# Two modulated layers: gated recurrence with pooling, then cached rotary attention

A Trainium2 kernel in Tile, and a series of changes to it. Each change is traced through the code, then its result is given.

The kernel keeps activations transposed, in three token tiles of 512, 512 and 256 columns and eight 128-row blocks, and splits each projection operand into a high and a low `F32R` part so that three PE matmuls per block build one fp32 sum in PSUM. Phase A does the first layer's projections, recurrence and pooling; `mid_phase` does its output projection, the residual, the second norm and the second layer's gate; the later phases do attention and the last projection. The `Issue` class decides the code order at build time: generators run as tasks by priority when a clock, advanced by `mm` and `transpose` and, when no fill can go on, moved to the next task's time, passes their yielded delay, and `proj_fill` steps fill the time between. `tc.manual_schedule` keeps that code order on the engines it names, while Tile may reorder the others. Tile also sets all semaphores and gives each tag's slots, for example two `ht`, three `acc` and two `bc` in the middle phase.

## The inputs

The reference program's inputs, by name, type and shape:

~~~text
x_prompt: float32 [1, 256, 1024]
x_sample: float32 [1, 1024, 1024]
c: float32 [1, 1024]
state_hgrn: float32 [1, 1, 2, 4, 128, 128]
cache_k: float32 [1, 1, 512, 2, 128]
cache_v: float32 [1, 1, 512, 2, 128]
c_ctx: float32 [1024]
ada_w: float32 [2, 1024, 3072]
ada_b: float32 [2, 3072]
norm_pre: float32 [2, 1024]
norm_post: float32 [2, 1024]
rec_w_in: float32 [1, 1024, 3584]
rec_lb_logits: float32 [1, 2, 512]
rec_head_norm: float32 [1, 128]
pool_w: float32 [1, 4, 128, 128]
pool_scale: float32 [1, 512]
rec_w_out: float32 [1, 1024, 1024]
att_w_in: float32 [1, 1024, 2560]
att_q_norm: float32 [1, 128]
att_k_norm: float32 [1, 128]
att_w_out: float32 [1, 1024, 1024]
~~~

## The kernel

This version passes the check below. Parts that the changes do not touch are left out, as marked.

~~~python
from contextlib import ExitStack
import concourse.bass as bass
import concourse.tile as tile
from concourse import mybir
from concourse._compat import with_exitstack
F32 = mybir.dt.float32
F32R = mybir.dt.float32r
I32 = mybir.dt.int32
U8 = mybir.dt.uint8
AF = mybir.ActivationFunctionType
ALU = mybir.AluOpType
AX = mybir.AxisListType
PSUM = bass.MemoryType.PSUM
DRAM = bass.MemoryType.DRAM
P = 128
D = 1024
KC = D // P
LAT = 1024
CTX = 256
TILES = ((0, 512), (512, 512), (1024, 256))
EPS = 1e-6
F_MIN = 1e-6
WINDOWS = (2, 4, 8, 16)
HEADS = 4
LEVELS = (1, 2, 4, 8, 16, 32, 64)
QHEADS = 8
HD = 128
PAST = 512
SCALE = HD ** -0.5
WPRI = 3000
CAT_US = 2.0
CAT_D = 6.0
RES_US = 1.5
MID_PB = 5
MID_P0 = 5
MID_A2 = 4
MID_PRI = 300
FPRI2 = 2000
POST_US = 3.2
FIN_ORDER = (((0,), range(8)), ((1, 2), range(3)), ((1,), range(3, 8)), ((2,), range(3, 8)))
WXB = 10
FPRI = 300
KD_US = 5.0
ROPE_US = 14.0
LEV_US = 7.0
MOD_US = 6.0
RSQRT_SEED = float(0x5F3759DF)
@with_exitstack
def kernel_body(
    ctx: ExitStack,
    tc: tile.TileContext,
    xT, cT, ada, ada_b, npre, npost, w0, lb, hnorm, pool_w, pool_s, w0o,
    w1q, w1g, w1o, qn, kn, ck, cv, st, ident_d, masks_d, rope_c, rope_s, edge_d,
    yT, nst, nk, nv,
):
    nc = tc.nc
    V, A, G, T = nc.vector, nc.scalar, nc.gpsimd, nc.tensor
    dma = nc.sync.dma_start
    cp = ctx.enter_context(tc.tile_pool(name="cp", bufs=1))
    dp = ctx.enter_context(tc.tile_pool(name="dp", bufs=1, space=DRAM))
    def const(name, src, shape):
        t = cp.tile(shape, F32, tag=name, name=name)
        dma(t, src)
        return t
# ... lines 65 to 70 left out
    def later(name, src, shape):
        t = cp.tile(shape, F32, tag=name, name=name)
        late_consts.append((t, src))
        return t
    post = later("post", npost, [P, 2, KC])
    hn = later("hn", hnorm, [P, 1])
    ps_t = later("ps_t", pool_s, [P, 4])
    inv_d = cp.tile([P, 1], F32, tag="inv_d", name="inv_d")
    V.memset(inv_d, 1.0 / D)
    one_c = cp.tile([P, 1], F32, tag="one_c", name="one_c")
    V.memset(one_c, 1.0)
    inv_h = cp.tile([P, 1], F32, tag="inv_h", name="inv_h")
    V.memset(inv_h, 1.0 / P)
    sil_c = cp.tile([P, KC, 2], F32, tag="sil_c", name="sil_c")
    A.activation(sil_c, c_raw, AF.Sigmoid)
    V.tensor_tensor(sil_c, sil_c, c_raw, op=ALU.mult)
    lo_b = cp.tile([P, 8], F32, tag="lo_b", name="lo_b")
    one_lo = cp.tile([P, 8], F32, tag="one_lo", name="one_lo")
    def lower_bounds():
        e = cp.tile([P, 8], F32, tag="lb_e", name="lb_e")
        r = cp.tile([P, 8], F32, tag="lb_r", name="lb_r")
# ... lines 92 to 98 left out
    mod = [cp.tile([P, 24, 2], F32, tag=f"mod{l}", name=f"mod{l}") for l in range(2)]
    a_pre = [cp.tile([P, KC, 2], F32, tag=f"apre{l}", name=f"apre{l}") for l in range(2)]
    g_post = [cp.tile([P, KC, 2], F32, tag=f"gpost{l}", name=f"gpost{l}") for l in range(2)]
    cat_d = [
        [[dp.tile([P, n], F32, tag=f"cat{l}_{k}_{i}", name=f"cat{l}_{k}_{i}") for i, (_, n) in enumerate(TILES)]
         for k in range(KC)] for l in range(2)
    ]
    x1_d = [[dp.tile([P, n], F32, tag=f"x1_{k}_{i}", name=f"x1_{k}_{i}") for i, (_, n) in enumerate(TILES)] for k in range(KC)]
    g_d = [[dp.tile([P, n], F32, tag=f"g_{k}_{i}", name=f"g_{k}_{i}") for i, (_, n) in enumerate(TILES)] for k in range(KC)]
    q_d = [[dp.tile([P, n], F32, tag=f"q_{k}_{i}", name=f"q_{k}_{i}") for i, (_, n) in enumerate(TILES)] for k in range(KC)]
    small = ctx.enter_context(tc.tile_pool(name="small", bufs=3))
    def rsqrt_cols(src, n, scale):
        v = small.tile([P, 16], F32, tag="rs_v", name="rs_v")[:, :n]
        V.tensor_scalar(v, src, scale, EPS, op0=ALU.mult, op1=ALU.add)
        i = small.tile([P, 16], I32, tag="rs_i", name="rs_i")[:, :n]
        t = small.tile([P, 16], F32, tag="rs_t", name="rs_t")[:, :n]
        y = small.tile([P, 16], F32, tag="rs_y", name="rs_y", bufs=4)[:, :n]
        V.tensor_scalar(i, v.bitcast(I32), 1, None, op0=ALU.logical_shift_right)
        V.tensor_scalar(y.bitcast(I32), i, -1.0, RSQRT_SEED, op0=ALU.mult, op1=ALU.add)
        for _ in range(3):
            V.tensor_tensor(t, y, y, op=ALU.mult)
            V.scalar_tensor_tensor(t, t, -0.5, v, op0=ALU.mult, op1=ALU.mult)
            V.scalar_tensor_tensor(y, t, 1.5, y, op0=ALU.add, op1=ALU.mult)
        return y
    def channel_rstd(sq, n, inv, ps_sm, ps_bc, bc_tag):
        nch = n // P
        pc = ps_sm.tile([P, 16], F32, tag="sm", name="pc")[:, :nch]
        for c in range(nch):
            T.matmul(pc[:, c : c + 1], sq[:, c * P : (c + 1) * P], inv, start=True, stop=True)
        y = rsqrt_cols(pc, nch, 1.0)
        return row_bcast(y, nch, ps_bc, bc_tag)
    def row_bcast(cols, nch, ps_bc, bc_tag):
        pb = ps_bc.tile([P, 512], F32, tag=bc_tag, name="pb")
        for c in range(nch):
            T.matmul(pb[:, c * P : (c + 1) * P], cols[:, c : c + 1].to_broadcast([P, P]), ident, start=True, stop=True)
        return pb
    def mod_bias(l, jb, pm):
        V.tensor_tensor(
            mod[l][:, 4 * jb : 4 * jb + 4, :], pm,
            adab[:, l, 4 * jb : 4 * jb + 4].unsqueeze(2).to_broadcast([P, 4, 2]), op=ALU.add)
    def ada_tile(l, jb, k, pool, tag, bufs):
        raw = pool.tile([P, 512], F32, tag=tag, name="ada_raw", bufs=bufs)
        dma(raw, ada[l, k * P : (k + 1) * P, jb * 512 : (jb + 1) * 512])
        return raw
    def mod_block_pe(l, jb, raws, pool, ps_big, big_tag, ps_sm):
        pr = ps_big.tile([P, 512], F32, tag=big_tag, name="mod_row")[:2]
        for k in range(KC):
            T.matmul(pr, sil_c[:, k, :], raws(k), start=(k == 0), stop=(k == KC - 1))
        row = pool.tile([2, 512], F32, tag="mrow", name="mrow")
        A.copy(row, pr)
        pm = ps_sm.tile([P, 16], F32, tag="sm", name="pm")[:, :8].rearrange("p (j s) -> p j s", s=2)
# ... lines 150 to 172 left out
    def mod_cols(l, jb, acc, ps_sm):
        pm = ps_sm.tile([P, 16], F32, tag="sm", name="pm")[:, :8].rearrange("p (j s) -> p j s", s=2)
        for j in range(4):
            for s in range(2):
                T.matmul(pm[:, j, s : s + 1], acc[s][:, j * P : (j + 1) * P], one_c, start=True, stop=True)
        mod_bias(l, jb, pm)
    def mod_pre(l, kb):
        k = slice(4 * kb, 4 * kb + 4)
        V.scalar_tensor_tensor(
            a_pre[l][:, k, :], mod[l][:, KC + 4 * kb : KC + 4 * kb + 4, :], 1.0,
            pre[:, l, k].unsqueeze(2).to_broadcast([P, 4, 2]), op0=ALU.add, op1=ALU.mult)
    def mod_post(l):
        V.tensor_tensor(
            g_post[l], mod[l][:, 2 * KC :, :], post[:, l, :].unsqueeze(2).to_broadcast([P, KC, 2]), op=ALU.mult)
    def seq_of(i):
        return 0 if i < 2 else 1
    def prenorm_stats(l, i, xs, tp, ps_sm, ps_bc, bc_tag):
        n = TILES[i][1]
        acc = tp.tile([P, 512], F32, tag="acc", name="acc")[:, :n]
        for k in range(KC):
            if k == 0:
                A.activation(acc, xs[k], AF.Square)
            else:
                sq = tp.tile([P, 512], F32, tag="sq", name="sq")[:, :n]
# ... lines 197 to 199 left out
    def prenorm_apply(l, i, xs, pb, hh, hl, tp, ks=range(KC)):
        n = TILES[i][1]
        s = seq_of(i)
        for k in ks:
            t = tp.tile([P, 512], F32, tag="ht", name="ht")[:, :n]
# ... lines 205 to 207 left out
    def alloc_h(pool, l, lazy=False):
        def high_slot(i, k, dtype=F32R):
            return pool.tile([P, TILES[i][1]], dtype, tag=f"hh{i}_{k}", name=f"hh{l}_{i}_{k}")
        hh = [[None if lazy else high_slot(i, k) for k in range(KC)] for i in range(len(TILES))]
        hl = [[None] * KC for _ in TILES]
        def low_slot(i, k, dtype):
            return pool.tile([P, TILES[i][1]], dtype, tag=f"hl{i}_{k}", name=f"hl{l}_{i}_{k}")
        return hh, hl, low_slot, high_slot
    wp = ctx.enter_context(tc.tile_pool(name="wp", bufs=1))
    def raw_w(src, name="w_raw"):
        raw = wp.tile([P, 512], F32, tag="wr", name=name, bufs=3)
        dma(raw, src)
        return raw
    def w_pair():
        return [wp.tile([P, 512], F32R, tag="wx", name=n, bufs=WXB) for n in ("w_hi", "w_lo")]
# ... lines 223 to 230 left out
    hp0_cm = tc.tile_pool(name="hp0", bufs=1)
    hp0 = hp0_cm.__enter__()
    hh, hl, low0, _ = alloc_h(hp0, 0)
    class Issue:
        def __init__(self):
            self.clock = 0.0
            self.tasks = []
            self.fills = []
        def spend(self, us):
            self.clock += us
        def spawn(self, prio, gen, delay=0.0):
            self.tasks.append([self.clock + delay, prio, gen])
        def run(self):
            while self.tasks or self.fills:
                best = None
                for t in self.tasks:
                    ok = t[0]() if callable(t[0]) else t[0] <= self.clock
                    if ok and (best is None or t[1] < best[1]):
                        best = t
                if best is not None:
                    r = next(best[2], None)
                    if r is None:
                        self.tasks.remove(best)
                    else:
                        best[0] = r if callable(r) else self.clock + r
                    continue
                r = "end"
                while self.fills and r == "end":
                    r = next(self.fills[0], "end")
                    if r == "end":
                        self.fills.pop(0)
                if r == "end" or r == "blocked":
                    later = [t[0] for t in self.tasks if not callable(t[0]) and t[0] > self.clock]
                    if later:
                        self.clock = min(later)
                    elif self.tasks or self.fills:
                        assert r == "end" and not self.tasks, "no task can go on"
    def mm(out, lhsT, rhs, start, stop):
        T.matmul(out, lhsT, rhs, start=start, stop=stop)
        n = 1
        for x in out.shape[1:]:
            n *= x
        iss.spend(max(n, 256) / 2370.0 if lhsT.dtype == F32R else max(n, 128) / 600.0)
    def transpose(out, src):
        T.transpose(out, src, ident)
        iss.spend(0.11)
    def load_w(src, pri=WPRI, **kw):
        wh, wl = [], []
        for half in range(2):
            with tc.high_priority(offset=pri):
                raw = raw_w(src[:, half * 512 : (half + 1) * 512])
                hi, lo = split_w(raw, **kw)
            wh += [hi[:, k * P : (k + 1) * P] for k in range(4)]
            wl += [lo[:, k * P : (k + 1) * P] for k in range(4)]
        return wh, wl
    def proj_fill(pool, name, i, w, rh, rl, done):
        n = TILES[i][1]
        ps = pool.tile([P, 512], F32, tag="pj", name=name)[:, :n]
        for k in range(KC):
            mm(ps, w[0][k], rh[k], k == 0, False)
            mm(ps, w[0][k], rl[k], False, False)
            mm(ps, w[1][k], rh[k], False, k == KC - 1)
            if k < KC - 1:
                yield 0
        done(ps)
        yield 0
    def chunk_fills(chunks, load, first=None):
        w = first[0] if first else load(chunks[0][0])
        for j, (src, cond, tiles) in enumerate(chunks):
            while not cond():
                yield "blocked"
            nxt = load(chunks[j + 1][0]) if j + 1 < len(chunks) else None
            for make in tiles:
                yield from make(w)
            w = nxt
    iss = Issue()
    ch, cl = [[[None] * KC for _ in TILES] for _ in range(2)]
    def cat_split(i, k, raw, lo_eng):
        n = TILES[i][1]
        ch[i][k] = hp0.tile([P, n], F32R, tag=f"hh{i}_{k}", name=f"ch{i}_{k}")
        cl[i][k] = hp0.tile([P, n], F32R, tag=f"hl{i}_{k}", name=f"cl{i}_{k}")
        A.copy(ch[i][k], raw)
        lo_eng.tensor_tensor(cl[i][k], raw, ch[i][k].bitcast(F32), op=ALU.subtract)
    cat_raw, w_mid = [], []
    def phase_a(es):
        ent = es.enter_context
        rp = ent(tc.tile_pool(name="ra", bufs=1, reuse_waits="tile"))
        pj = ent(tc.tile_pool(name="a_pj", bufs=3, space=PSUM, reuse_waits="tile"))
        lv = ent(tc.tile_pool(name="a_lv", bufs=2, space=PSUM, reuse_waits="tile"))
        ms = ent(tc.tile_pool(name="a_ms", bufs=2, space=PSUM, reuse_waits="tile"))
        sm = ent(tc.tile_pool(name="a_sm", bufs=1, space=PSUM, reuse_waits="tile"))
        pw_t = rp.tile([P, 4, P], F32, tag="pw", name="pw_t")
        edge = rp.tile([P, 4, 16], F32, tag="edge", name="edge")
        masks = rp.tile([P, 7, P], U8, tag="masks", name="masks")
        ORDER = (1, 0, 2)
        seen = set()
        def has(*keys):
            return lambda: all(k in seen for k in keys)
        def r1(tag, i):
            return rp.tile([P, TILES[i][1]], F32, tag=f"{tag}_{i}", name=f"{tag}_{i}")
        def r2(tag, i):
            return rp.tile([P, 2, TILES[i][1]], F32, tag=f"{tag}_{i}", name=f"{tag}_{i}")
        def silu_evac(ps, out):
            A.activation(out, ps, AF.Sigmoid)
            V.tensor_tensor(out, ps, out, op=ALU.mult)
        def halves(ap, h):
            v = ap.rearrange("p (b two h) -> p b two h", two=2, h=h)
            return v[:, :, 0, :], v[:, :, 1, :]
        def cut(t, off, ln, lev):
            x = t[:, 0, off : off + ln]
            gap = t.ap[1][0]
            return bass.AP(x.tensor, x.offset, [list(x.ap[0]), [2 * lev, ln // (2 * lev)], [lev + gap, 2], [1, lev]])
        Q, F, VT, GT, GP, U, GOT = {}, {}, {}, {}, {}, {}, {}
        def levels(h, i):
# ... lines 345 to 358 left out
            pl = lv.tile([P, 512], F32, tag="lv", name="lv_d")[:, :n]
# ... lines 360 to 364 left out
            def kcopy(lev):
                kc = r1("KC", i)
                A.copy(kc.rearrange("p (b two h) -> p b two h", two=2, h=lev), cut(k2, 0, n, lev))
                return kc
            kc = kcopy(1)
            yield 1.0
            for li, lev in enumerate(LEVELS):
                pl = lv.tile([P, 512], F32, tag="lv", name=f"lv_{lev}")[:, :n]
# ... lines 373 to 394 left out
                else:
                    t2 = small.tile([P, 2, 4], F32, tag="tot", name="tot", bufs=6)[:, :, :nb]
# ... lines 397 to 407 left out
        def vtrans(h, i):
# ... lines 409 to 411 left out
            pt = ms.tile([P, 512], F32, tag="ms", name="vtp")[:, :n]
# ... lines 413 to 416 left out
        def s_tile(tag):
            return rp.tile([P, P], F32, tag=tag, name=tag, bufs=6 if tag == "SF" else 9)
# ... lines 419 to 426 left out
        def out(h, i, sf, sb):
# ... lines 428 to 434 left out
            po = ms.tile([P, 512], F32, tag="ms", name="po")[:, :n]
# ... lines 436 to 444 left out
            sq = rp.tile([P, 512], F32, tag="sq", name="sq", bufs=2)[:, :n]
# ... lines 446 to 450 left out
            pc = sm.tile([P, 16], F32, tag="sm", name="pc")[:, :nch]
# ... lines 452 to 457 left out
            pb = ms.tile([P, 512], F32, tag="ms", name="pb")[:, :n]
# ... lines 459 to 464 left out
        def finish(h):
# ... lines 466 to 473 left out
            def update(i, d):
# ... lines 475 to 477 left out
                pt = ms.tile([P, 512], F32, tag="ms", name="kt_p")[:, :n]
# ... lines 479 to 481 left out
                kt = rp.tile([P, 512], F32, tag="kt", name="kt", bufs=2)[:, :n]
# ... lines 483 to 485 left out
                pu = ms.tile([P, 512], F32, tag="ms", name="u_p")[:, :n]
# ... lines 487 to 490 left out
            def chunk(u, c):
                return u[:, c * P : (c + 1) * P]
            def back(i, u):
                for c in range(3, -1, -1):
                    cc = 4 * i + c
                    if cc > 0:
                        sb[cc - 1] = step(sb[cc], GOT[h, i][3][:, 1, c : c + 1], chunk(u, c), "SB")
            def fwd(i, u):
                for c in range(4):
                    cc = 4 * i + c
                    if cc < 7:
                        sf[cc + 1] = step(sf[cc], GOT[h, i][3][:, 0, c : c + 1], chunk(u, c), "SF")
# ... lines 503 to 505 left out
            uf1 = rp.tile([P, 512], F32, tag="UF", name="UF")
# ... lines 507 to 528 left out
        LOFF = 8
        COFF = LAT + 24
        UW = LAT + CTX + 32
        pos = (LOFF, LOFF + 512, COFF)
        def pool_tail(g):
# ... lines 534 to 537 left out
            for i in (0, 1, 2):
# ... lines 539 to 541 left out
                while st_ < w:
                    span -= st_
                    b = rp.tile([P, 528], F32, tag=f"pb{tog}", name=f"pb{tog}")[:, :span]
# ... lines 545 to 551 left out
                d = rp.tile([P, 528], F32, tag=f"pb{tog}", name="pd")[:, :n]
# ... lines 553 to 558 left out
                pp = ms.tile([P, 512], F32, tag="ms", name="pp")[:, :n]
# ... lines 560 to 566 left out
        MENG = V
        AENG = {mybir.EngineType.PE}
        def modulations():
            for l, jb in ((0, 4), (0, 5), (1, 2), (1, 0), (1, 3), (1, 1), (1, 4), (1, 5)):
                acc = [rp.tile([P, 512], F32, tag=f"macc{s}", name=f"macc{s}") for s in range(2)]
# ... lines 572 to 580 left out
                pm = sm.tile([P, 16], F32, tag="sm", name="pm")[:, :8].rearrange("p (j s) -> p j s", s=2)
# ... lines 582 to 590 left out
        def pf(oc, i, done):
            return lambda w: proj_fill(pj, f"pj_{oc}_{i}", i, w, hh[i], hl[i], done)
        def c_q(h, tiles=ORDER):
            def done(i, ps):
                Q[i] = r1("Q", i)
                silu_evac(ps, Q[i])
            cond = has(*[("got", h - 1, i) for i in range(3)]) if h else has(*[("h", i) for i in tiles])
            return w0[8 + h], cond, [pf(8 + h, i, lambda ps, i=i: done(i, ps)) for i in tiles]
        def c_f(h, d, tiles=ORDER):
            col = d * 4 + h
            def done(i, ps):
# ... lines 602 to 609 left out
            return w0[12 + col], cond, [pf(12 + col, i, lambda ps, i=i: done(i, ps)) for i in tiles]
        def c_v(h, tiles=ORDER):
            def done(i, ps):
                VT[i] = r1("V", i)
                A.copy(VT[i], ps)
                iss.spawn(2, vtrans(h, i))
# ... lines 616 to 618 left out
            def done(i, ps):
                GT[i] = r1("G", i)
                silu_evac(ps, GT[i])
                seen.add(("g", h, i))
            cond = has(*[("g_used", h - 1, i) for i in range(3)]) if h else has()
            return w0[24 + h], cond, [pf(24 + h, i, lambda ps, i=i: done(i, ps)) for i in (0, 1, 2)]
        GROUPS = (3, 2, 1, 0)
        def c_u(g):
            def done(i, ps):
                if i == 0:
                    U[0] = rp.tile([P, UW], F32, tag="pu", name="pu")
# ... lines 630 to 651 left out
        SLOT_TAGS = (("K2", 0), ("Q2", 0), ("F", 0), ("K2", 1)), (("Q2", 1), ("A", 0), ("A", 1), ("V", 0), ("V", 1), ("G", 0), ("G", 1))
# ... lines 653 to 663 left out
        X = {}
        def x_of(i, k):
            return X[i, k]
        def x_load(i):
            o, n = TILES[i]
            for k in range(KC):
                X[i, k] = low0(i, k, F32)
                dma(X[i, k], xT[:, k, o : o + n])
        def x_squares(i, acc, eng):
            n = TILES[i][1]
            for k in range(KC):
                if k == 0:
                    A.activation(acc, x_of(i, k), AF.Square)
                else:
                    sq = rp.tile([P, 512], F32, tag="sq", name="sq", bufs=2)[:, :n]
                    A.activation(sq, x_of(i, k), AF.Square)
                    eng.tensor_tensor(acc, acc, sq, op=ALU.add)
        def x_cols(i, acc):
            nch = TILES[i][1] // P
            pc = sm.tile([P, 16], F32, tag="sm", name="pc")[:, :nch]
            for c in range(nch):
                mm(pc[:, c : c + 1], acc[:, c * P : (c + 1) * P], inv_d, True, True)
            return rsqrt_cols(pc, nch, 1.0)
        def x_rows(i, y):
            n = TILES[i][1]
            pb = ms.tile([P, 512], F32, tag="ms", name="pb")[:, :n]
            for c in range(n // P):
                mm(pb[:, c * P : (c + 1) * P], y[:, c : c + 1].to_broadcast([P, P]), ident, True, True)
            return pb
        def x_apply(i, pb, ks):
            n = TILES[i][1]
            s = seq_of(i)
            def low(k, t):
                hl[i][k] = low0(i, k, F32R)
                V.scalar_tensor_tensor(
                    hl[i][k], t, mod[0][:, k, s : s + 1], hh[i][k].bitcast(F32), op0=ALU.add, op1=ALU.subtract)
            held = None
            for k in ks:
                t = rp.tile([P, 512], F32, tag="kt", name="ht", bufs=2)[:, :n]
                V.scalar_tensor_tensor(t, x_of(i, k), a_pre[0][:, k, s : s + 1], pb, op0=ALU.mult, op1=ALU.mult)
                A.activation(hh[i][k], t, AF.Identity, bias=mod[0][:, k, s : s + 1])
                if held:
                    low(*held)
                held = (k, t)
            low(*held)
        def mod_rows(jb, raws, pause, ks=range(KC), sums=None):
            pr = lv.tile([P, 512], F32, tag="lv", name="mod_row")[:2]
# ... lines 711 to 716 left out
            pm = sm.tile([P, 16], F32, tag="sm", name="pm")[:, :8].rearrange("p (j s) -> p j s", s=2)
# ... lines 718 to 734 left out
        def small_loads():
# ... lines 736 to 739 left out
            for li in range(7):
                mf = rp.tile([P, 512], F32, tag="GP_1", name="mf")[:, :P]
# ... lines 742 to 744 left out
        def load_more():
            for src, cond, tiles in (c_q(0, (1,)), c_f(0, 0, (1,))):
                parts.append((tiles[0], load_w(src, pri=0)))
        def opening():
            r2_ = ada_load(2, 0)
            x_load(1)
            r0_ = ada_load(0, 1)
            acc = rp.tile([P, 512], F32, tag="macc0", name="xacc")
# ... lines 753 to 759 left out
            yield from mod_rows(0, r0_, 0.0)
            pb = x_rows(1, y)
            r1_ = ada_load(1, 1)
            x_load(0)
            x_load(2)
            x_apply(1, pb, range(4))
            yield from mod_rows(3, r3_, 0.0)
            mod_pre(0, 1)
            seen.add("h1a")
            sums = [rp.tile([P, 528], F32, tag=f"pb{s}", name=f"msum{s}")[:, :512] for s in range(2)]
            mod_sums(r1_, sums, range(4, 8))
            acc0 = rp.tile([P, 512], F32, tag="macc1", name="xacc")
            x_squares(0, acc0, V)
            acc2 = rp.tile([P, 512], F32, tag="UF", name="xacc")[:, :CTX]
# ... lines 774 to 776 left out
            yield from mod_rows(1, r1_, 0.0, range(4), sums)
            x_apply(1, pb, range(4, 8))
            yield 2.0
            seen.add(("h", 1))
# ... lines 781 to 788 left out
        def opening_fill():
# ... lines 790 to 792 left out
            for j in range(3):
                if j == 2:
                    src, cond, tiles = c_f(0, 1, (1,))
                    gens.append(tiles[0](load_w(src, pri=0)))
                for _ in range(4):
                    next(gens[j])
# ... lines 799 to 801 left out
            for j in range(3):
                yield from gens[j]
                if j == 0:
                    first.append(load_w(c_v(0)[0]))
        rest = (0, 2)
        chunks = [c_v(0, (1,)), c_q(0, rest), c_f(0, 0, rest), c_f(0, 1, rest), c_v(0, rest)]
        for h in range(HEADS):
            g = 3 - h
            if h:
                chunks += [c_q(h), c_f(h, 0), c_f(h, 1), c_v(h)]
            chunks += [c_u(g), c_gp(g), c_g(h)] if h < 3 else [c_g(h), c_u(g), c_gp(g)]
            for j, i in enumerate(ORDER):
                iss.spawn(3 + j, levels(h, i))
            iss.spawn(0, finish(h))
            iss.spawn(8, pool_tail(g))
        iss.spawn(0, opening())
        iss.spawn(9, modulations(), 70.0)
        iss.fills.append(opening_fill())
        iss.fills.append(chunk_fills(chunks, load_w, first))
        iss.run()
    AENG = {mybir.EngineType.PE, mybir.EngineType.DVE}
    with ExitStack() as es, tc.manual_schedule(engines=AENG):
        phase_a(es)
    hp_cm = tc.tile_pool(name="hp1", bufs=1, side="right", reuse_waits="tile")
    hp = hp_cm.__enter__()
    hh1, hl1, low1, high1 = alloc_h(hp, 1, lazy=True)
    MIDENG = {mybir.EngineType.PE, mybir.EngineType.DVE}
    def mid_phase(es):
        ent = es.enter_context
        rp = ent(tc.tile_pool(name="rm", bufs=1, reuse_waits="tile"))
        pj = ent(tc.tile_pool(name="m_pj", bufs=4, space=PSUM, reuse_waits="tile"))
        bc = ent(tc.tile_pool(name="m_bc", bufs=2, space=PSUM, reuse_waits="tile"))
        sm = ent(tc.tile_pool(name="m_sm", bufs=1, space=PSUM, reuse_waits="tile"))
        seen = set()
        def has(*keys):
            return lambda: all(k in seen for k in keys)
        def ring(tag, n, bufs):
            return rp.tile([P, 512], F32, tag=tag, name=tag, bufs=bufs)[:, :n]
        acc = {}
        def load_cat(i):
            for k in range(KC):
                raw = high1(i, k, F32)
                dma(raw, cat_d[0][k][i])
                cat_split(i, k, raw, V)
                yield CAT_US
        Y = {}
        def y_of(i, k):
            return Y[i, k]
        def out_done(o, i, ps):
            n = TILES[i][1]
            Y[i, o] = low1(i, o, F32)
            A.copy(Y[i, o], ps)
            if o == 0:
                acc[i] = ring("acc", n, 3)
                A.activation(acc[i], ps, AF.Square)
            else:
                sq = ring("sq", n, 2)
                A.activation(sq, ps, AF.Square)
                V.tensor_tensor(acc[i], acc[i], sq, op=ALU.add)
            if o == KC - 1:
                iss.spawn(1 + i, post_chain(i))
        def stats(src, n):
            nch = n // P
            pc = sm.tile([P, 16], F32, tag="sm", name="pc")[:, :nch]
            for c in range(nch):
                mm(pc[:, c : c + 1], src[:, c * P : (c + 1) * P], inv_d, True, True)
            with tc.high_priority(offset=MID_PRI):
                y = rsqrt_cols(pc, nch, 1.0)
            yield MID_PB
            pb = bc.tile([P, 512], F32, tag="bc", name="pb")[:, :n]
            for c in range(nch):
                mm(pb[:, c * P : (c + 1) * P], y[:, c : c + 1].to_broadcast([P, P]), ident, True, True)
            return pb
        def post_chain(i):
            o_, n = TILES[i]
            s = seq_of(i)
            yield MID_P0
            pb = yield from stats(acc[i], n)
            a2 = ring("acc", n, 3)
            for k in range(KC):
                y = y_of(i, k)
                xr = high1(i, k, F32)
                dma(xr, xT[:, k, o_ : o_ + n])
                V.scalar_tensor_tensor(y, y, g_post[0][:, k, s : s + 1], pb, op0=ALU.mult, op1=ALU.mult)
                V.tensor_tensor(y, y, xr, op=ALU.add)
                dma(x1_d[k][i], y)
                if k % 2:
                    yield RES_US
                if k == 0:
                    A.activation(a2, y, AF.Square)
                else:
                    sq = ring("sq", n, 2)
                    A.activation(sq, y, AF.Square)
                    V.tensor_tensor(a2, a2, sq, op=ALU.add)
            yield MID_A2
            pb = yield from stats(a2, n)
            def low(k, t):
                hl1[i][k] = low1(i, k, F32R)
                V.scalar_tensor_tensor(
                    hl1[i][k], t, mod[1][:, k, s : s + 1], hh1[i][k].bitcast(F32), op0=ALU.add, op1=ALU.subtract)
            for k in range(0, KC, 2):
                held = []
                for x in (k, k + 1):
                    t = ring("ht", n, 2)
                    V.scalar_tensor_tensor(
                        t, y_of(i, x), a_pre[1][:, x, s : s + 1], pb, op0=ALU.mult, op1=ALU.mult)
                    hh1[i][x] = high1(i, x)
                    A.activation(hh1[i][x], t, AF.Identity, bias=mod[1][:, x, s : s + 1])
                    held.append((x, t))
                for x, t in held:
                    low(x, t)
                yield RES_US
            yield 2.0
            seen.add(("h", i))
        def g_done(o, i, ps):
            n = TILES[i][1]
            sg = ring("sg", n, 2)
            A.activation(sg, ps, AF.Sigmoid)
            V.tensor_tensor(sg, ps, sg, op=ALU.mult)
            dma(g_d[o][i], sg)
        def po(o, i):
            return lambda w: proj_fill(pj, f"po_{i}_{o}", i, w, ch[i], cl[i], lambda ps: out_done(o, i, ps))
        def pg(o, i):
            return lambda w: proj_fill(pj, f"pg_{i}_{o}", i, w, hh1[i], hl1[i], lambda ps: g_done(o, i, ps))
        iss.spawn(9, (x for i in (2, 1) for x in load_cat(i)), CAT_D)
        chunks = []
        for tiles in ((0,), (2, 1)):
            chunks += [(w0o[o], has(), [po(o, i) for i in tiles]) for o in range(KC)]
        for tiles in ((0,), (2, 1)):
            cond = has(*[("h", i) for i in tiles])
            chunks += [(w1g[o], cond, [pg(o, i) for i in tiles]) for o in range(KC)]
        iss.fills.append(chunk_fills(chunks, lambda src: load_w(src, act_hi=True), w_mid))
        iss.run()
    with ExitStack() as es, tc.manual_schedule(engines=MIDENG):
        mid_phase(es)
    hp0_cm.__exit__(None, None, None)
    kvp = tc.tile_pool(name="kv", bufs=1, reuse_waits="tile")
    kv = kvp.__enter__()
    NKC = (PAST + LAT) // P
    slot = lambda tag, n: kv.tile([P, n], F32R, tag=tag, name=tag)
# ... lines 942 to 949 left out
    VSPLIT = 7
    VLEFT = 1
    BENG = {mybir.EngineType.PE}
    vwork = [(i, c) for i in range(3) for c in range(TILES[i][1] // P)]
    def load_block(col):
        whs, wls = [], []
        for kk in range(KC // 2):
            with tc.high_priority(offset=WPRI):
                raw = raw_w(w1q[col, :, kk * 512 : (kk + 1) * 512])
                hi, lo = split_w(raw, act_hi=True, lo_eng=V if kk % 2 else G)
# ... lines 960 to 962 left out
    def tok_steps(ps, i, c, w):
        s = slice(c * P, (c + 1) * P)
        for k in range(KC):
            mm(ps, hh1[i][k][:, s], w[0][k], k == 0, False)
            mm(ps, hh1[i][k][:, s], w[1][k], False, False)
            mm(ps, hl1[i][k][:, s], w[0][k], False, k == KC - 1)
            yield 0
# ... lines 970 to 976 left out
    def phase_b(es):
        ent = es.enter_context
        rp = ent(tc.tile_pool(name="rb", bufs=2, reuse_waits="tile"))
        pj = ent(tc.tile_pool(name="b_pj", bufs=5, space=PSUM, reuse_waits="tile"))
        tr = ent(tc.tile_pool(name="b_tr", bufs=3, space=PSUM, reuse_waits="tile"))
        seen = set()
        def has(*keys):
            return lambda: all(k in seen for k in keys)
        rc = rp.tile([P, 8, HD], F32, tag="rc", name="rc", bufs=1)
        dma(rc, rope_c)
        rs = rp.tile([P, 8, HD], F32, tag="rs", name="rs", bufs=1)
        dma(rs, rope_s)
        qn_t = rp.tile([P, HD], F32, tag="qn", name="qn_t", bufs=1)
        dma(qn_t, qn.to_broadcast([P, HD]))
        V.tensor_scalar(qn_t, qn_t, SCALE, None, op0=ALU.mult)
        kn_t = rp.tile([P, HD], F32, tag="kn", name="kn_t", bufs=1)
        dma(kn_t, kn.to_broadcast([P, HD]))
        def t256(tag, bufs=2):
            return rp.tile([P, 256], F32, tag=tag, name=tag, bufs=bufs)
# ... lines 996 to 1009 left out
        def heads_t(z):
            pt = tr.tile([P, 512], F32, tag="tr", name="tr")
            for j in range(2):
                s = slice(j * P, (j + 1) * P)
                transpose(pt[:, s], z[:, s])
            return pt
# ... lines 1016 to 1032 left out
        def normed(b, i, zs, ss):
# ... lines 1034 to 1036 left out
            if b < 4:
                qe = [rp.tile([P, 512], F32, tag=f"qe{j}", name=f"qe{j}")[:, : nch * P] for j in range(2)]
            ready = []
            for c in range(nch):
# ... lines 1041 to 1045 left out
                if b == 4 and i == 2:
                    dma(nk[c * P : (c + 1) * P, :], z)
                ready.append(rope(z, 4 * i + c) if i < 2 else z)
            yield ROPE_US
            for c in range(nch):
# ... lines 1051 to 1064 left out
        def block(b):
            def make(i):
                def gen(w):
                    nch = TILES[i][1] // P
                    zs = []
                    ss = small.tile([P, 8], F32, tag="ss", name="ss")[:, : 2 * nch]
                    for c in range(nch):
                        ps = pj.tile([P, 512], F32, tag="pj", name=f"tok_{b}_{i}_{c}")[:, :256]
                        yield from tok_steps(ps, i, c, w)
                        z = t256("zr", 8)
                        A.copy(z, ps)
                        sq = t256("sq", 3)
                        A.activation(sq, ps, AF.Square)
                        V.tensor_reduce(
                            ss[:, 2 * c : 2 * c + 2], sq.rearrange("p (h d) -> p h d", d=HD), axis=AX.X, op=ALU.add)
                        zs.append(z)
                        yield 0
                    iss.spawn(b, normed(b, i, zs, ss))
                return gen
            return b, has(), [make(i) for i in range(3)]
        def vgen(i, c):
            def gen(w):
                ps = pj.tile([P, 512], F32, tag="pj", name=f"v_{i}_{c}")[:, :256]
                yield from tok_steps(ps, i, c, w)
                v_store(i, c, ps, None)
                vw.append(w)
            return gen
# ... lines 1092 to 1100 left out
    def phase_c(es):
        ent = es.enter_context
        rp = ent(tc.tile_pool(name="rc", bufs=2, reuse_waits="tile"))
        ss = ent(tc.tile_pool(name="c_s", bufs=4, space=PSUM, reuse_waits="tile"))
        pt_p = ent(tc.tile_pool(name="c_pt", bufs=2, space=PSUM, reuse_waits="tile"))
        po_p = ent(tc.tile_pool(name="c_po", bufs=2, space=PSUM, reuse_waits="tile"))
        def head_setup(i, h):
# ... lines 1108 to 1115 left out
            q = wp.tile([P, 512], F32, tag="wr", name="q", bufs=3)[:, :n]
            dma(q, q_d[h][i])
            g = rp.tile([P, 512], F32, tag="g", name="g", bufs=3)[:, :n]
            dma(g, g_d[h][i])
            qh = rp.tile([P, 512], F32R, tag="qh", name="qh")[:, :n]
            ql = rp.tile([P, 512], F32R, tag="ql", name="ql")[:, :n]
            G.tensor_scalar(qh, q, 1.0, 0.0, op0=ALU.mult, op1=ALU.add)
            G.tensor_tensor(ql, q, qh.bitcast(F32), op=ALU.subtract)
            sums = small.tile([P, 4, 3], F32, tag="sums", name="sums")
            return dict(i=i, h=h, n=n, kvh=kvh, groups=groups, kh=kh, kl=kl, vb=vb, g=g, qh=qh, ql=ql, sums=sums)
        def units(hd):
            if len(hd["groups"]) > 1:
                return [[(qc, gi, ko, kn_, 0) for gi, (ko, kn_) in enumerate(hd["groups"])]
                        for qc in range(hd["n"] // P)]
            return [[(qc, 0, 0, CTX, qc) for qc in range(hd["n"] // P)]]
        def unit_setup(hd, parts):
            rows = parts[-1][4] + 1
            u = dict(hd=hd, parts=parts, rows=rows, sps=[])
            u["mx"] = small.tile([P, 4], F32, tag="mx", name="mx")
            u["p"] = rp.tile([P, 1536], F32, tag="p", name="p", bufs=2)
            return u
        def score_part(u, x):
# ... lines 1138 to 1141 left out
            ps = ss.tile([P, 512], F32, tag="s", name="s_ps")[:, :kn_]
# ... lines 1143 to 1150 left out
        def expo_bias(u):
            u["nm"] = u["mx"]
            if u["rows"] == 1:
                u["nm"] = small.tile([P, 1], F32, tag="nm", name="nm")
                V.tensor_reduce(u["nm"], u["mx"][:, : len(u["parts"])], axis=AX.X, op=ALU.max, negate=True)
        def expo_part(u, x):
            qc, gi, ko, kn_, row = u["parts"][x]
            o = x * 512 if u["rows"] == 1 else x * CTX
            A.activation(u["p"][:, o : o + kn_], u["sps"][x], AF.Exp, bias=u["nm"][:, row : row + 1],
                         accum_out=u["hd"]["sums"][:, qc, gi : gi + 1])
        def transpose_part(u, x):
            hd = u["hd"]
            if "pth" not in hd:
                if not late:
                    hp_cm.__exit__(None, None, None)
                    rt_cm = tc.tile_pool(name="rt", bufs=2, side="right", reuse_waits="tile")
                    late.append(fin_stack.enter_context(rt_cm))
                for t in ("pth", "ptl"):
                    if hd["i"] < 2:
                        hd[t] = [late[0].tile([P, 4, 512], F32R, tag=f"{t}{gi}", name=f"{t}{gi}")
                                 for gi in range(len(hd["groups"]))]
                    else:
                        pc = wp.tile([P, 512], F32R, tag="wx", name=t, bufs=WXB)
# ... lines 1174 to 1178 left out
            pt = pt_p.tile([P, 512], F32, tag="pt", name="pt")
# ... lines 1180 to 1185 left out
            if gi == 2:
                pc = wp.tile([P, 512], F32, tag="wr", name="pc", bufs=3)
# ... lines 1188 to 1194 left out
        def low_part(u):
            if u["lo"] is not None:
                u["lo"]()
                u["lo"] = None
        def totals(hd):
            n = hd["n"]
            nq = n // P
            if len(hd["groups"]) > 1:
                tot = small.tile([P, 4], F32, tag="stot", name="stot")[:, :nq]
# ... lines 1204 to 1206 left out
            rcol = small.tile([P, 4], F32, tag="rcol", name="rcol")[:, :nq]
            V.reciprocal(rcol, tot)
            rd = dp.tile([n], F32, tag=f"rd{hd['h']}_{hd['i']}", name=f"rd{hd['h']}_{hd['i']}")
            dma(rd.rearrange("(c p) -> p c", p=P), rcol)
            rb = wp.tile([P, 512], F32, tag="wr", name="rb", bufs=3)[:, :n]
            dma(rb, rd.unsqueeze(0).to_broadcast([P, n]))
            G.tensor_tensor(hd["g"], hd["g"], rb, op=ALU.mult)
        def values(hd):
# ... lines 1215 to 1217 left out
            def part(j, q):
                if j == 0 and q == 0:
                    hd["po"] = po_p.tile([P, 512], F32, tag="po", name="po")[:, :n]
# ... lines 1221 to 1238 left out
        def v_items(i, c):
            def steps():
                ps = po_p.tile([P, 512], F32, tag="po", name=f"v_{i}_{c}")[:, :256]
                yield from tok_steps(ps, i, c, vw)
                raw = wp.tile([P, 512], F32, tag="wr", name="vraw", bufs=3)[:, :256] if i == 2 else None
                v_store(i, c, ps, raw)
# ... lines 1245 to 1285 left out
    def cat_load(i, raw, hi, lo, k):
        dma(raw, cat_d[1][k][i])
        A.copy(hi, raw)
        V.tensor_tensor(lo, raw, hi.bitcast(F32), op=ALU.subtract)
        fh[i].append(hi)
        fl[i].append(lo)
    def wide(i):
        quad = lambda tag, dt: late[0].tile([P, 4, 512], dt, tag=tag, name=f"{tag}_{i}")
# ... lines 1294 to 1299 left out
    def first():
        wide(0)
        w_first.append(load_w(w1o[0], act_hi=True))
# ... lines 1303 to 1305 left out
    def fin_phase(es):
        ent = es.enter_context
        rp = ent(tc.tile_pool(name="rf", bufs=1, reuse_waits="tile"))
        pj = ent(tc.tile_pool(name="f_pj", bufs=4, space=PSUM, reuse_waits="tile"))
        bc = ent(tc.tile_pool(name="f_bc", bufs=2, space=PSUM, reuse_waits="tile"))
        sm = ent(tc.tile_pool(name="f_sm", bufs=1, space=PSUM, reuse_waits="tile"))
        def ring(tag, n, bufs):
            return rp.tile([P, 512], F32, tag=tag, name=tag, bufs=bufs)[:, :n]
# ... lines 1314 to 1316 left out
        for k in range(KC):
            n = TILES[2][1]
            raw = rp.tile([P, n], F32, tag="craw", name="craw", bufs=3)
            hi, lo = [rp.tile([P, n], F32R, tag=f"{t}2_{k}", name=f"{t}2_{k}") for t in ("ch", "cl")]
            cat_load(2, raw, hi, lo, k)
        quads = {i: [late[0].tile([P, 4, 512], F32, tag=t, name=f"y_{i}") for t in ("pth0", "ptl0")] for i in range(2)}
        y2, xr2 = [[rp.tile([P, 2, TILES[2][1]], F32, tag=f"{t}{o}", name=f"{t}{o}") for o in range(KC // 2)]
# ... lines 1324 to 1326 left out
        def post_chain(i):
            o_, n = TILES[i]
            nch = n // P
            s = seq_of(i)
            yield 2.0
            pc = sm.tile([P, 16], F32, tag="sm", name="pc")[:, :nch]
            for c in range(nch):
                mm(pc[:, c : c + 1], acc[i][:, c * P : (c + 1) * P], inv_d, True, True)
            with tc.high_priority(offset=FPRI2):
                r = rsqrt_cols(pc, nch, 1.0)
            yield POST_US
            pb = bc.tile([P, 512], F32, tag="bc", name="pb")[:, :n]
            for c in range(nch):
                mm(pb[:, c * P : (c + 1) * P], r[:, c : c + 1].to_broadcast([P, P]), ident, True, True)
            for k in range(KC):
                y = ys[i, k]
                V.scalar_tensor_tensor(y, y, g_post[1][:, k, s : s + 1], pb, op0=ALU.mult, op1=ALU.mult)
                if i == 2:
                    if k % 2:
                        y = y2[k // 2]
                        (G if k < 4 else V).tensor_tensor(y, y, xr2[k // 2], op=ALU.add)
                        dma(yT[:, k - 1 : k + 1, o_ : o_ + n], y)
                else:
                    xr = ring("xr", n, 4)
                    dma(xr, x1_d[k][i])
                    (G if k % 2 else V).tensor_tensor(y, y, xr, op=ALU.add)
                    dma(yT[:, k, o_ : o_ + n], y)
# ... lines 1354 to 1369 left out
        def loader(key):
            return w_first.pop() if w_first else load_w(w1o[key[0]], act_hi=True)
        def po(o, i):
            return lambda w: proj_fill(pj, f"po_{i}_{o}", i, w, fh[i], fl[i], lambda ps: done(o, i, ps))
        always = lambda: True
# ... lines 1375 to 1379 left out
_INS = ["xT", "cT", "ada", "ada_b", "npre", "npost", "w0", "lb", "hnorm", "pool_w", "pool_s", "w0o",
        "w1q", "w1g", "w1o", "qn", "kn", "ck", "cv", "st", "ident", "masks", "rope_c", "rope_s", "edge"]
_OUTS = [("yT", (P, KC, LAT + CTX)), ("nst", (2, HEADS, P, P)), ("nk", (CTX, 256)), ("nv", (CTX, 256))]
# ... lines 1383 to 1439 left out
def kernel(**inputs):
# ... lines 1441 to 1446 left out
    for name in _INS:
        a = data[name]
        arrays[f"in_{name}"] = a
        args.append(nc.dram_tensor(f"in_{name}", a.shape, mybir.dt.from_np(a.dtype), kind="ExternalInput").ap())
    for name, shape in _OUTS:
        args.append(nc.dram_tensor(f"out_{name}", shape, F32, kind="ExternalOutput").ap())
# ... lines 1453 to 1463 left out
~~~

## The check

Each version is built for the chip and then run in the instruction-level simulator with its race detector on. The run must end, and the outputs must be finite and agree with the reference within bounds. A version can fail by a data race (a PSUM bank conflict among them), a semaphore race, a deadlock, NaN or inf, wrong values, a read of memory that it has not written, or a refusal by the build. The simulator fills memory that was never written with NaN and refuses most reads of bytes that still belong to an earlier tile. Tile gives a tile its slot at its first write; tiles of one tag take their slots in the order in which the code first writes them, while other ready work may be reordered; a deadlock over slots is found when the kernel is built.

## Change 1, to the kernel above

~~~diff
--- before.py
+++ after.py
@@ -28,12 +28,11 @@
 PAST = 512
 SCALE = HD ** -0.5
 WPRI = 3000
-CAT_US = 2.0
-CAT_D = 6.0
-RES_US = 1.5
+OUT_ORDER = (((0,), range(8)), ((2, 1), range(4)), ((2,), range(4, 8)), ((1,), range(4, 8)))
+G_ORDER = (((0,), range(8)), ((2,), range(4)), ((2, 1), range(4, 8)), ((1,), range(4)))
 MID_PB = 5
 MID_P0 = 5
-MID_A2 = 4
+MID_A2 = 8
 MID_PRI = 300
 FPRI2 = 2000
 POST_US = 3.2
@@ -825,7 +824,7 @@
     hp_cm = tc.tile_pool(name="hp1", bufs=1, side="right", reuse_waits="tile")
     hp = hp_cm.__enter__()
     hh1, hl1, low1, high1 = alloc_h(hp, 1, lazy=True)
-    MIDENG = {mybir.EngineType.PE, mybir.EngineType.DVE}
+    MIDENG = {mybir.EngineType.PE}
     def mid_phase(es):
         ent = es.enter_context
         rp = ent(tc.tile_pool(name="rm", bufs=1, reuse_waits="tile"))
@@ -843,7 +842,6 @@
                 raw = high1(i, k, F32)
                 dma(raw, cat_d[0][k][i])
                 cat_split(i, k, raw, V)
-                yield CAT_US
         Y = {}
         def y_of(i, k):
             return Y[i, k]
@@ -885,32 +883,23 @@
                 V.scalar_tensor_tensor(y, y, g_post[0][:, k, s : s + 1], pb, op0=ALU.mult, op1=ALU.mult)
                 V.tensor_tensor(y, y, xr, op=ALU.add)
                 dma(x1_d[k][i], y)
-                if k % 2:
-                    yield RES_US
                 if k == 0:
                     A.activation(a2, y, AF.Square)
                 else:
                     sq = ring("sq", n, 2)
                     A.activation(sq, y, AF.Square)
                     V.tensor_tensor(a2, a2, sq, op=ALU.add)
-            yield MID_A2
+            yield MID_A2 + n / 32.0
             pb = yield from stats(a2, n)
-            def low(k, t):
+            for k in range(KC):
+                y = y_of(i, k)
+                t = ring("ht", n, 2)
+                V.scalar_tensor_tensor(t, y, a_pre[1][:, k, s : s + 1], pb, op0=ALU.mult, op1=ALU.mult)
+                hh1[i][k] = high1(i, k)
+                A.activation(hh1[i][k], t, AF.Identity, bias=mod[1][:, k, s : s + 1])
                 hl1[i][k] = low1(i, k, F32R)
                 V.scalar_tensor_tensor(
                     hl1[i][k], t, mod[1][:, k, s : s + 1], hh1[i][k].bitcast(F32), op0=ALU.add, op1=ALU.subtract)
-            for k in range(0, KC, 2):
-                held = []
-                for x in (k, k + 1):
-                    t = ring("ht", n, 2)
-                    V.scalar_tensor_tensor(
-                        t, y_of(i, x), a_pre[1][:, x, s : s + 1], pb, op0=ALU.mult, op1=ALU.mult)
-                    hh1[i][x] = high1(i, x)
-                    A.activation(hh1[i][x], t, AF.Identity, bias=mod[1][:, x, s : s + 1])
-                    held.append((x, t))
-                for x, t in held:
-                    low(x, t)
-                yield RES_US
             yield 2.0
             seen.add(("h", i))
         def g_done(o, i, ps):
@@ -923,13 +912,14 @@
             return lambda w: proj_fill(pj, f"po_{i}_{o}", i, w, ch[i], cl[i], lambda ps: out_done(o, i, ps))
         def pg(o, i):
             return lambda w: proj_fill(pj, f"pg_{i}_{o}", i, w, hh1[i], hl1[i], lambda ps: g_done(o, i, ps))
-        iss.spawn(9, (x for i in (2, 1) for x in load_cat(i)), CAT_D)
+        load_cat(2)
+        load_cat(1)
         chunks = []
-        for tiles in ((0,), (2, 1)):
-            chunks += [(w0o[o], has(), [po(o, i) for i in tiles]) for o in range(KC)]
-        for tiles in ((0,), (2, 1)):
+        for tiles, os in OUT_ORDER:
+            chunks += [(w0o[o], has(), [po(o, i) for i in tiles]) for o in os]
+        for tiles, os in G_ORDER:
             cond = has(*[("h", i) for i in tiles])
-            chunks += [(w1g[o], cond, [pg(o, i) for i in tiles]) for o in range(KC)]
+            chunks += [(w1g[o], cond, [pg(o, i) for i in tiles]) for o in os]
         iss.fills.append(chunk_fills(chunks, lambda src: load_w(src, act_hi=True), w_mid))
         iss.run()
     with ExitStack() as es, tc.manual_schedule(engines=MIDENG):
~~~

The change leaves only PE in `MIDENG`, issues both `load_cat` calls up front, splits the projections by `OUT_ORDER` and `G_ORDER`, and applies the second norm one `k` at a time without pauses. Two things are to be checked: whether each output block and tile pair is projected exactly once with `o == KC - 1` last, and whether `Y`, `xr`, `hl1` and `hh1` take shared slots only after earlier readers finish.

`OUT_ORDER` gives tile 0 `range(8)`, and tiles 2 and 1 each `range(4)` followed by `range(4, 8)`. That is 24 pairs, each once, with o = 0 first and o = 7 last in every tile. So `acc[i]` starts with the square at `o == 0`, receives seven adds, and only then is `post_chain(i)` spawned. `G_ORDER` also names eight blocks per tile; tile 1 takes 4 to 7 before 0 to 3, but `g_done` sums nothing across blocks and stores to `g_d[o][i]`, and each group waits through `has` for its tiles' `"h"` keys.

The one-slot tag `hh{i}_{k}` holds `raw` (tiles 2 and 1), then `xr`, then `hh1[i][k]`. `cat_split` reads `raw`, and `V.tensor_tensor(y, y, xr, op=ALU.add)` reads `xr`, both before the next tenant in code. Tag `hl{i}_{k}` holds `Y[i, k]`, whose squares, store to `x1_d` and multiply into `t` all precede `hl1[i][k]`. Each `t` has both readers in its own iteration, and each `pb` is read out with no pause between. Each of these slot waits therefore points at earlier code, which the fixed PE order satisfies.

Verdict: it passes the check.

Result: the version passed the check.

## Change 2, on top of change 1

~~~diff
--- before.py
+++ after.py
@@ -28,11 +28,12 @@
 PAST = 512
 SCALE = HD ** -0.5
 WPRI = 3000
-OUT_ORDER = (((0,), range(8)), ((2, 1), range(4)), ((2,), range(4, 8)), ((1,), range(4, 8)))
-G_ORDER = (((0,), range(8)), ((2,), range(4)), ((2, 1), range(4, 8)), ((1,), range(4)))
+CAT_US = 2.0
+CAT_D = 6.0
+RES_US = 2.0
 MID_PB = 5
 MID_P0 = 5
-MID_A2 = 8
+MID_A2 = 10
 MID_PRI = 300
 FPRI2 = 2000
 POST_US = 3.2
@@ -824,7 +825,7 @@
     hp_cm = tc.tile_pool(name="hp1", bufs=1, side="right", reuse_waits="tile")
     hp = hp_cm.__enter__()
     hh1, hl1, low1, high1 = alloc_h(hp, 1, lazy=True)
-    MIDENG = {mybir.EngineType.PE}
+    MIDENG = {mybir.EngineType.PE, mybir.EngineType.DVE}
     def mid_phase(es):
         ent = es.enter_context
         rp = ent(tc.tile_pool(name="rm", bufs=1, reuse_waits="tile"))
@@ -842,6 +843,7 @@
                 raw = high1(i, k, F32)
                 dma(raw, cat_d[0][k][i])
                 cat_split(i, k, raw, V)
+                yield CAT_US
         Y = {}
         def y_of(i, k):
             return Y[i, k]
@@ -883,6 +885,8 @@
                 V.scalar_tensor_tensor(y, y, g_post[0][:, k, s : s + 1], pb, op0=ALU.mult, op1=ALU.mult)
                 V.tensor_tensor(y, y, xr, op=ALU.add)
                 dma(x1_d[k][i], y)
+                if k % 2:
+                    yield RES_US
                 if k == 0:
                     A.activation(a2, y, AF.Square)
                 else:
@@ -900,6 +904,8 @@
                 hl1[i][k] = low1(i, k, F32R)
                 V.scalar_tensor_tensor(
                     hl1[i][k], t, mod[1][:, k, s : s + 1], hh1[i][k].bitcast(F32), op0=ALU.add, op1=ALU.subtract)
+                if k % 2:
+                    yield RES_US
             yield 2.0
             seen.add(("h", i))
         def g_done(o, i, ps):
@@ -912,14 +918,13 @@
             return lambda w: proj_fill(pj, f"po_{i}_{o}", i, w, ch[i], cl[i], lambda ps: out_done(o, i, ps))
         def pg(o, i):
             return lambda w: proj_fill(pj, f"pg_{i}_{o}", i, w, hh1[i], hl1[i], lambda ps: g_done(o, i, ps))
-        load_cat(2)
-        load_cat(1)
+        iss.spawn(9, (x for i in (2, 1) for x in load_cat(i)), CAT_D)
         chunks = []
-        for tiles, os in OUT_ORDER:
-            chunks += [(w0o[o], has(), [po(o, i) for i in tiles]) for o in os]
-        for tiles, os in G_ORDER:
+        for tiles in ((0,), (2, 1)):
+            chunks += [(w0o[o], has(), [po(o, i) for i in tiles]) for o in range(KC)]
+        for tiles in ((0,), (2, 1)):
             cond = has(*[("h", i) for i in tiles])
-            chunks += [(w1g[o], cond, [pg(o, i) for i in tiles]) for o in os]
+            chunks += [(w1g[o], cond, [pg(o, i) for i in tiles]) for o in range(KC)]
         iss.fills.append(chunk_fills(chunks, lambda src: load_w(src, act_hi=True), w_mid))
         iss.run()
     with ExitStack() as es, tc.manual_schedule(engines=MIDENG):
~~~

The change adds DVE to `MIDENG`, makes `load_cat` a delayed task, adds `RES_US` pauses inside `post_chain`, and restores the plain projection order. Two things are to be checked: whether `ch` and `cl` of a tile are assigned before `proj_fill` uses them, and whether DVE, in code order, can always free the `ht` and `bc` slots when post chains interleave at the pauses.

`proj_fill` reads `rh[k]` and `rl[k]` only in step k, three matmuls or 0.648 of the clock at 512 columns. Tile 0 fills 64 steps, 41.5. The cat task starts at 6.5 and returns every four steps, 2.59: tile 2 is split by 24.6, before its first use at 41.5. Tile 1's last block is split by 45.4, and step 7 of `po(0, 1)` begins no earlier than 48.6; earlier blocks have more margin.

Each `t` is read by `A.activation` and by the `hl1[i][k]` line before `yield RES_US`. No pause leaves a `t` with a reader still to be issued, so two `ht` slots serve any interleaving.

A chain holds one `pb` at a time, since the residual loop's reads precede the second `stats`. Tile 0's last `pb` read comes 55.0 of delays, 3.4 of matmuls and at most 7.1 of rounding after its spawn: 65.5. On that clock `post_chain(2)` is spawned at 60.4 and writes its first `pb` past 70. Only chains 2 and 1 then share the two `bc` slots.

Verdict: it passes the check.

Result: the version passed the check.

## Change 3, on top of change 2

~~~diff
--- before.py
+++ after.py
@@ -30,10 +30,10 @@
 WPRI = 3000
 CAT_US = 2.0
 CAT_D = 6.0
-RES_US = 2.0
+RES_US = 1.5
 MID_PB = 5
 MID_P0 = 5
-MID_A2 = 10
+MID_A2 = 4
 MID_PRI = 300
 FPRI2 = 2000
 POST_US = 3.2
@@ -893,19 +893,24 @@
                     sq = ring("sq", n, 2)
                     A.activation(sq, y, AF.Square)
                     V.tensor_tensor(a2, a2, sq, op=ALU.add)
-            yield MID_A2 + n / 32.0
+            yield MID_A2
             pb = yield from stats(a2, n)
-            for k in range(KC):
-                y = y_of(i, k)
-                t = ring("ht", n, 2)
-                V.scalar_tensor_tensor(t, y, a_pre[1][:, k, s : s + 1], pb, op0=ALU.mult, op1=ALU.mult)
-                hh1[i][k] = high1(i, k)
-                A.activation(hh1[i][k], t, AF.Identity, bias=mod[1][:, k, s : s + 1])
+            def low(k, t):
                 hl1[i][k] = low1(i, k, F32R)
                 V.scalar_tensor_tensor(
                     hl1[i][k], t, mod[1][:, k, s : s + 1], hh1[i][k].bitcast(F32), op0=ALU.add, op1=ALU.subtract)
+            held = []
+            for k in range(KC):
+                t = ring("ht", n, 2)
+                V.scalar_tensor_tensor(t, y_of(i, k), a_pre[1][:, k, s : s + 1], pb, op0=ALU.mult, op1=ALU.mult)
+                hh1[i][k] = high1(i, k)
+                A.activation(hh1[i][k], t, AF.Identity, bias=mod[1][:, k, s : s + 1])
+                if held:
+                    low(*held)
+                held = (k, t)
                 if k % 2:
                     yield RES_US
+            low(*held)
             yield 2.0
             seen.add(("h", i))
         def g_done(o, i, ps):
~~~

The change shortens `RES_US` and `MID_A2`, and delays each `low` call in `post_chain` until the next `k` has issued its multiply and activation. Two things are to be checked: whether every add into `a2` precedes, in DVE order, anything that waits on the matmuls of `stats`, and whether the two `ht` slots suffice in DVE code order when another chain runs at `yield RES_US`.

The k = 7 add `V.tensor_tensor(a2, a2, sq, op=ALU.add)` is issued before `yield MID_A2`. The matmuls of `stats` follow the pause, and the first DVE reader of `pc`, in `rsqrt_cols`, follows them. A smaller `MID_A2` moves only the issue time, so no add stands behind its own consumer.

Iteration k writes `t`, then calls `low` for k - 1. At each `yield RES_US` of this loop the newest `t` is kept in `held`, its DVE reader still to come. Count the clock from the spawn of `post_chain(2)`; `post_chain(1)` is spawned 5.18 later. Chain 2 enters this loop at 31.5 and pauses after k = 5 from 35.4 to 36.9. Chain 1's `MID_PB` ends at 36.06, so it runs at the step ending at 36.7.

Chain 1's k = 0 takes the one free `ht` slot. Its k = 1 finds both taken: by chain 2's `t` of k = 5 and its own of k = 0. Their readers, chain 2's `low` for 5 and chain 1's `low` for 0, both follow that write on DVE, which `MIDENG` keeps in code order. Neither slot can return: deadlock.

Verdict: it deadlocks.

Result: the version deadlocked.

~~~text
DeadlockException: Deadlock detected!
Tile ht_7825 (needed by I-7826, InstTensorScalarPtr from kernel.py::905) is waiting for a slot of tag 'ht' (without tag= or offset=, a tile's tag is its name) of pool 'rm' (bufs=2); all of that tag's slots are held by ht_7791, ht_7821.
Tile sg_7983 (needed by I-7984, InstActivation from kernel.py::919) is waiting for a slot of tag 'sg' (without tag= or offset=, a tile's tag is its name) of pool 'rm' (bufs=2); all of that tag's slots are held by sg_7875, sg_7942.
Tile w_hi_8065 (needed by I-8067, InstTensorCopy from kernel.py::226) is waiting for a slot of tag 'wx' of pool 'wp' (bufs=10); all of that tag's slots are held by w_hi_7948, w_hi_7954, w_hi_7989, w_hi_7995, w_hi_8059, w_lo_7949, w_lo_7955, w_lo_7990, w_lo_7996, w_lo_8060.
[cut]
~~~

## Change 4, on top of change 2

~~~diff
--- before.py
+++ after.py
@@ -30,10 +30,10 @@
 WPRI = 3000
 CAT_US = 2.0
 CAT_D = 6.0
-RES_US = 2.0
+RES_US = 1.5
 MID_PB = 5
 MID_P0 = 5
-MID_A2 = 10
+MID_A2 = 4
 MID_PRI = 300
 FPRI2 = 2000
 POST_US = 3.2
@@ -885,27 +885,30 @@
                 V.scalar_tensor_tensor(y, y, g_post[0][:, k, s : s + 1], pb, op0=ALU.mult, op1=ALU.mult)
                 V.tensor_tensor(y, y, xr, op=ALU.add)
                 dma(x1_d[k][i], y)
-                if k % 2:
-                    yield RES_US
                 if k == 0:
                     A.activation(a2, y, AF.Square)
                 else:
                     sq = ring("sq", n, 2)
                     A.activation(sq, y, AF.Square)
                     V.tensor_tensor(a2, a2, sq, op=ALU.add)
-            yield MID_A2 + n / 32.0
+            yield MID_A2
             pb = yield from stats(a2, n)
-            for k in range(KC):
-                y = y_of(i, k)
-                t = ring("ht", n, 2)
-                V.scalar_tensor_tensor(t, y, a_pre[1][:, k, s : s + 1], pb, op0=ALU.mult, op1=ALU.mult)
-                hh1[i][k] = high1(i, k)
-                A.activation(hh1[i][k], t, AF.Identity, bias=mod[1][:, k, s : s + 1])
+            def low(k, t):
                 hl1[i][k] = low1(i, k, F32R)
                 V.scalar_tensor_tensor(
                     hl1[i][k], t, mod[1][:, k, s : s + 1], hh1[i][k].bitcast(F32), op0=ALU.add, op1=ALU.subtract)
+            held = []
+            for k in range(KC):
+                t = ring("ht", n, 2)
+                V.scalar_tensor_tensor(t, y_of(i, k), a_pre[1][:, k, s : s + 1], pb, op0=ALU.mult, op1=ALU.mult)
+                hh1[i][k] = high1(i, k)
+                A.activation(hh1[i][k], t, AF.Identity, bias=mod[1][:, k, s : s + 1])
+                if held:
+                    low(*held)
+                held = (k, t)
                 if k % 2:
                     yield RES_US
+            low(*held)
             yield 2.0
             seen.add(("h", i))
         def g_done(o, i, ps):
~~~

The change removes the pauses from the residual loop of `post_chain`, shortens `RES_US` and the `MID_A2` delay, and issues each `low` call one `k` later. Two things are to be checked: whether the `t` kept in `held` across `yield RES_US` leaves the `ht` slots obtainable for any other chain in DVE order, and whether the unbroken residual loop can get its `xr` and `sq` slots without waiting on later DVE work.

Each iteration writes `t`, calls `low` for the previous k, and stores `held = (k, t)`; for odd k it then yields. So each of these pauses leaves one `ht` tile whose `low` lies after the pause. From the spawn of `post_chain(2)`, with `post_chain(1)` spawned 5.18 later and steps of 0.648, chain 2 enters the loop at 23.7 and pauses after k = 5 from 27.6 to 29.1. Chain 1's second `MID_PB` ends at 28.28, so it runs at 28.9, inside that pause.

On DVE, fixed in code order, chain 1's k = 0 takes the free slot. Its k = 1 write needs another, but the two are held by chain 2's `t` of k = 5 and chain 1's of k = 0. Both `low` calls that would release them come behind this write, so DVE waits on itself.

In the residual loop, `xr` uses a separate tag `hh{i}_{k}` per block, whose earlier tenant `raw` was read in `cat_split`, and each `sq` is read by the add of its own iteration. That loop waits on nothing later; the `ht` circle alone stops the build.

Verdict: it deadlocks.

Result: the version deadlocked.

~~~text
DeadlockException: Deadlock detected!
Tile ht_7755 (needed by I-7756, InstTensorScalarPtr from kernel.py::903) is waiting for a slot of tag 'ht' (without tag= or offset=, a tile's tag is its name) of pool 'rm' (bufs=2); all of that tag's slots are held by ht_7734, ht_7751.
Tile sg_7901 (needed by I-7902, InstActivation from kernel.py::917) is waiting for a slot of tag 'sg' (without tag= or offset=, a tile's tag is its name) of pool 'rm' (bufs=2); all of that tag's slots are held by sg_7779, sg_7858.
Tile pg_0_7_7958 (needed by I-7959, InstMatmult from kernel.py::269) is waiting for a slot of tag 'pj' of pool 'm_pj' (bufs=4); all of that tag's slots are held by pg_0_3_7703, pg_0_4_7795, pg_0_5_7874, pg_0_6_7917.
[cut]
~~~
